# A change to a kernel

A Trainium2 kernel in raw Bass. Each change is traced through the code before it is run; then its result is given, and at the end why.

## The inputs

From the reference program:

~~~python
D_MODEL = 1024
BATCH = 1
SEQ = 256
DEPTH = 2
EPS = 1e-6
D_FF = 2816
CONV_WIDTH = 4
D_RG = D_MODEL // 2
RG_BLOCKS = 8
RG_C = 8.0
ML_HEADS = 4
D_ML = D_MODEL // 2
ML_HEAD_DIM = D_ML // ML_HEADS
ML_CHUNK = 128
D_AB_IN = 2 * D_RG + 4 * D_ML + 2 * ML_HEADS
NSA_HEADS = 16
NSA_GROUPS = 4
NSA_HEAD_DIM = 64
NSA_KV = NSA_GROUPS * NSA_HEAD_DIM
NSA_WIDTH = NSA_HEADS * NSA_HEAD_DIM
CMP_BLOCK = 32
CMP_STRIDE = 16
CMP_HIDDEN = 256
SEL_BLOCK = 64
SEL_TOPN = 8
WINDOW = 256
NSA_QBLOCK = 64
NSA_BRANCHES = 3
D_NSA_IN = NSA_WIDTH + 6 * NSA_KV + NSA_BRANCHES * NSA_HEADS
FORCED_SCORE = 1e6
N_EVEN = (DEPTH + 1) // 2
N_ODD = DEPTH // 2
DEPTH_2 = 1
CTX_LEN = 256
GRID_W = 64
POOL_WINDOWS = (2, 4, 8, 16)
POOL_WIDTH = D_MODEL // 2
POOL_GROUP = POOL_WIDTH // len(POOL_WINDOWS)
RET_HEADS = 4
RET_DK = 128
RET_DV = 256
RET_CHUNK = 128
ROPE_BASE = 10000.0
QK_WIDTH = RET_HEADS * RET_DK
V_WIDTH = RET_HEADS * RET_DV
OFF_POOL = 0
OFF_Q = OFF_POOL + POOL_WIDTH
def setup_inputs(seed=0):
    out = dict(first_inputs(seed))
    for name, value in second_inputs(seed + 1).items():
        if name != "x":
            out[name + "_2"] = value
    return out
def setup_inputs(seed=0):
    import zlib
    import numpy as np
    out = dict(_drawn_inputs(seed))
    spreads = {}
    factors = {'rg_b_r': 27.541,
     'rg_b_i': 8.0,
     'ml_conv_b': 5.144,
     'ml_b_i': 64.0,
     'nsa_pe_k': 8.0,
     'nsa_k_b1': 39.263,
     'nsa_v_b1': 7.943,
     'nsa_b_gate': 4.309,
     'norm_mix_g_2': 7.103,
     'norm_ffn_g_2': 36.376,
     'pool_scale_2': 3.134,
     'ret_norm_g_2': 24.036,
     'final_g_2': 7.757}
    for name, (base, spread) in spreads.items():
        noise = np.random.default_rng([zlib.crc32(name.encode()), seed]).standard_normal(out[name].shape)
        drawn = base * np.exp(spread * noise) if base else spread * noise
        out[name] = __import__('jax').numpy.asarray(drawn.astype(out[name].dtype))
    for name, factor in factors.items():
        out[name] = (out[name] * factor).astype(out[name].dtype)
    return out
~~~

## The kernel

This version passes the check below. Parts that the changes do not touch are left out, as marked.

~~~python
import concourse.bass as bass
from concourse import mybir
import numpy as np
from contextlib import ExitStack
F32 = mybir.dt.float32
F32R = mybir.dt.float32r
F16 = mybir.dt.float16
U32 = mybir.dt.uint32
ALU = mybir.AluOpType
ACT = mybir.ActivationFunctionType
AX = mybir.AxisListType
P = 128
T = 256
# ... lines 14 to 23 left out
CONV = 4
# ... lines 25 to 27 left out
N_CMP = (T - CMP_BLOCK) // CMP_STRIDE + 1
# ... lines 29 to 53 left out
        self.sem, self.base = sem, 0
    def at(self, n):
        return self.sem, n + self.base
class Chain:
    def __init__(self, eng, signal):
        self.eng, self.counter = eng, signal
    def __call__(self, ins):
        self.counter.base += 1
        ins.then_inc(self.counter.sem, 1)
# ... lines 63 to 65 left out
        self.nc, self.tag, self.at, self.end = nc, tag, start, end
# ... lines 67 to 78 left out
class Modulation:
    def __init__(self, kernel):
        self.k = kernel
        self.at = kernel.ring_end + 80384
# ... lines 83 to 88 left out
        self.rows, self.spill = work("rows", 2 * D), work("spill", D)
        self.late = [Arena(kernel.nc, f"modlate{kb}", kernel.ring_end + 1024 * kb, kernel.ring_end + 1024 * (kb + 4))("w", D)
                     for kb in (52, 65, 69, 73)]
        self.late_rows = Arena(kernel.nc, "modlaterows", kernel.ring_end + 48 * 1024, kernel.ring_end + 52 * 1024)("rows", D)
# ... lines 93 to 100 left out
    def cond_rows(self, part):
        return self.late_rows if part == "2B" else self.rows
    def load_rows(self, sp, part):
        rows = self.cond_rows(part)
        if COLUMNS[part][0]:
            sp.wait_ge(*self.summed.at(self.sums(COLUMNS[part][0])))
        sp.dma_start(rows, self.k.dram["cond_rows"][:, 0:rows.shape[1]].partition_broadcast(P).rearrange("p a d -> p (a d)")
                     ).then_inc(self.rows_here.sem, 16)
    def make_rows(self, act, part):
        at = list(COLUMNS).index(part) + 1
# ... lines 111 to 118 left out
    def column(self, dve, n, part):
        rows = self.cond_rows(part)
# ... lines 121 to 123 left out
        for s in range(2 if n < BOTH else 1):
            self.k.nc.vector.tensor_tensor_reduce(self.spill if n < BOTH and s == 0 else self.place(n), self.place(n),
                                                  rows[:, s * D:(s + 1) * D], 1.0, 0.0, ALU.mult, ALU.add,
# ... lines 127 to 152 left out
class Context:
    def __init__(self, kernel):
# ... lines 155 to 158 left out
        self.rows = work("in", TT * D).rearrange("p (t d) -> p t d", t=TT)
# ... lines 160 to 162 left out
        work.at = kernel.ring_end + 80 * 1024
# ... lines 164 to 173 left out
    def sync(self, sp):
        sp.wait_ge(*self.k.added.at(KD))
        sp.dma_start(self.rows, self.k.dram["ctx"].rearrange("(t p) d -> p t d", p=P)).then_inc(self.here.sem, 16)
# ... lines 177 to 181 left out
    def scalar_rows(self, act):
        s_ = self.k.nc.scalar
        act.wait_ge(*self.here.at(16 * 7))
        for t in range(TT):
            s_.activation(self.scaled_rows[:, t, :], self.rows[:, t, :], ACT.Square, accum_out=self.ss[:, t:t + 1]
                          ).then_inc(self.squared.sem, 1)
        act.wait_ge(*self.squared.at(TT))
        s_.activation(self.ss, self.ss, ACT.Sqrt, scale=1.0 / D, bias=self.k.eps).then_inc(self.var.sem, 1)
        act.wait_ge(*self.var.at(2))
        s_.activation(self.scaled_rows[:, 1, :], self.rows[:, 1, :], ACT.Copy, scale=self.ss[:, 1:2]).then_inc(self.scaled.sem, 1)
    def vector_rows(self, dve):
# ... lines 193 to 206 left out
        v_.tensor_scalar(self.scaled_rows[:, 0, :], self.rows[:, 0, :], self.ss[:, 0:1], None, ALU.mult).then_inc(self.scaled.sem, 1)
    def tensor(self, pe):
        pe.wait_ge(*self.scaled.at(TT))
        for k in range(KD):
            for t in range(TT):
                last = self.k.nc.tensor.transpose(self.k.psum[k // 2][:, (k % 2) * T + t * P:(k % 2) * T + (t + 1) * P],
                                                  self.scaled_rows[:, t, k * P:(k + 1) * P], self.k.ident)
# ... lines 214 to 239 left out
class Kernel:
    def __init__(self, nc, dram, out):
# ... lines 242 to 253 left out
        self.ident = keep("ident", P)
# ... lines 255 to 267 left out
        self.first, self.tiles = 0, 0
# ... lines 269 to 308 left out
    def counters(self, *names):
        return [self.counter(n) for n in names]
# ... lines 311 to 313 left out
        at = (n - N_TILES + 4) % RAW * TILE
        return self.raw[:, at:at + TILE]
    def parts(self, n):
        at = (self.highs(n) - (N_TILES - len(WHOLE)) + 1) % SPLIT * TILE
# ... lines 318 to 345 left out
    def make_high(self, act, n, loop=0):
# ... lines 347 to 352 left out
        cut = slice(0, self.width(n))
        self.nc.scalar.activation(self.parts(n)[0][:, cut], self.raw_slot(n)[:, cut], ACT.Copy).then_inc(self.high_done.sem, 1)
    def make_lows(self, pool, used_end):
        end = min(used_end + SPLIT, self.first + self.tiles)
        def low(n, loop=0):
# ... lines 358 to 366 left out
            for at, done in ((0, self.low_begun), (middle, self.low_done)):
                cut = slice(at, at + middle)
# ... lines 369 to 405 left out
    def product(self, out, stationary, moving, start, stop):
        (sh, sl), (mh, ml) = stationary, moving
        mm = self.nc.tensor.matmul
        mm(out, sh, mh, start=start, stop=False)
        mm(out, sh, ml, start=False, stop=False)
        return mm(out, sl, mh, start=False, stop=stop)
# ... lines 412 to 464 left out
    def banked_squares_act(self, act, sq):
        act.wait_ge(*self.xlow.at(KD))
        for b in range(KD // 2):
            ins = self.nc.scalar.activation(sq[:, 2 * b:2 * b + 2, :], self.banked(b), ACT.Square)
        ins.then_inc(self.squared.sem, 1)
# ... lines 470 to 490 left out
    def columns_pe(self, pe, bank, turned):
        pe.wait_ge(*self.root.at(1))
        for t in range(TT):
            last = self.nc.tensor.transpose(self.psum[bank][:, t * P:(t + 1) * P], self.R[:, t * P:(t + 1) * P], self.ident)
# ... lines 495 to 516 left out
    def cols_product(self, pe, g0, tile, actT, kn, b0, ready=None, done=None, banks=None):
        done = done or self.product_done
        for i in range(kn // 2):
# ... lines 520 to 522 left out
            for j in range(KD):
                if banks and i == j % 2 == 0:
                    pe.wait_ge(*banks(j // 2))
                for kk in range(2):
                    at = kk * D + j * P
                    last = self.mm(self.psum[b0 + j // 2][:, (j % 2) * T:(j % 2 + 1) * T],
                                   self.cut(w, slice(None), slice(at, at + P)), self.cut(actT, slice(None), 2 * i + kk),
# ... lines 530 to 535 left out
    def start(self):
        nc, ps = self.nc, self.psum
# ... lines 538 to 544 left out
        def _(sp):
            sp.dma_start(x_in[:, :, 0:512], x[:, :, 0:512]).then_inc(left.sem, 16)
            sp.dma_start(x_in[:, :, 512:], x[:, :, 512:]).then_inc(right.sem, 16)
            sp.dma_start(self.ident, self.dram["ident"]).then_inc(here.sem, 16)
            sp.dma_start(self.gains, self.dram["gains"].rearrange("p (n k) -> p n k", k=KD)).then_inc(here.sem, 16)
            tile = self.dram["stream"][0:1].rearrange("a p n -> p (a n)")
            for k in range(4):
                at = slice(k * 512, (k + 1) * 512)
# ... lines 553 to 563 left out
        def _(pe):
# ... lines 565 to 569 left out
            for b in range(KD // 2):
                if b == 2:
                    pe.wait_ge(*right.at(16))
                for k in (2 * b, 2 * b + 1):
                    for t in range(TT):
                        last = nc.tensor.transpose(ps[4 + b][:, (k % 2) * T + t * P:(k % 2) * T + (t + 1) * P],
                                                   x_in[:, t, k * P:(k + 1) * P], self.ident)
# ... lines 577 to 580 left out
    def ffn(self, g0, gain, part, beside=None, skip=0, early=None):
        nc, ps = self.nc, self.psum
        v_, s_ = nc.vector, nc.scalar
# ... lines 584 to 599 left out
        columns = lambda i: COLUMNS[part][each * (i - i0):each * (i - i0 + 1)] if i >= i0 else ()
# ... lines 601 to 604 left out
        bank = lambda i, up: ps[2 * (i % 2) + up]
# ... lines 606 to 631 left out
        def _(pe):
            def gate_up(i, second, loop):
# ... lines 634 to 638 left out
                for k in range(4):
# ... lines 640 to 651 left out
                    for c in range(4):
                        at = slice(k * 512 + c * P, k * 512 + (c + 1) * P)
# ... lines 654 to 656 left out
            def down(i, loop, start, stop):
# ... lines 658 to 661 left out
                for j in range(KD):
                    for f in range(2):
                        at = slice(f * D + j * P, f * D + (j + 1) * P)
# ... lines 665 to 694 left out
        def _(act):
            if first:
                for b in range(2):
                    self.spread_act(act, gain, (2 * b, 2 * b + 1))
                    for k in (2 * b, 2 * b + 1):
                        act.wait_ge(*(self.first_in[k] if k < 3 else self.loaded[0]).at(16))
                        at = slice(k * 512, (k + 1) * 512)
# ... lines 702 to 704 left out
                for i in (1, 2):
                    act.wait_ge(*self.loaded[i].at(16))
                    for k in range(4):
                        at = slice(k * 512, (k + 1) * 512)
# ... lines 709 to 746 left out
        def _(dve):
            if first:
                high, low = self.parts(g0)
                for b in range(2):
                    self.sum_dve(dve, b)
                    self.low_dve(dve, b, gain)
                    for k in (2 * b, 2 * b + 1):
                        at = slice(k * 512, (k + 1) * 512)
# ... lines 755 to 763 left out
                for i in (1, 2):
                    high, low = self.parts(g0 + i)
                    for k in range(4):
                        at = slice(k * 512, (k + 1) * 512)
# ... lines 768 to 820 left out
    def mm(self, out, lhsT, rhs, start, stop):
        if isinstance(lhsT, (tuple, list)):
            ins = self.product(out, lhsT, rhs, start, stop)
        else:
            ins = self.nc.tensor.matmul(out, lhsT, rhs, start=start, stop=stop)
        if self.owed:
            self.owed -= 1
            ins.then_inc(self.released.sem, 1)
        return ins
# ... lines 830 to 834 left out
    def settle(self, ins):
        if self.owed:
            self.owed -= 1
            ins.then_inc(self.released.sem, 1)
    def stationary_cols(self, out, w, c, actT, fresh=None, rest=None):
        for k in range(KD):
# ... lines 841 to 844 left out
            last = self.mm(out, self.cut(w, slice(None), slice(k * 256 + c * P, k * 256 + (c + 1) * P)),
                           self.cut(actT, slice(None), k), k == 0, k == KD - 1)
        return last
    def moving_cols(self, pe, outs, g0, tile, actT, done, last_use=True, fresh=None, between=None):
        for k in range(KD):
# ... lines 850 to 853 left out
            w = self.cut(self.ring_tile(pe, g0, tile + k // 4, k % 4 < 2), slice(None), slice((k % 4) * 512, (k % 4 + 1) * 512))
            for t in range(TT):
                last = self.mm(outs[t], self.cut(actT, slice(None), k, slice(t * P, (t + 1) * P)), w, k == 0, k == KD - 1)
# ... lines 857 to 860 left out
    def rows_product(self, pe, g0, tile, actT, kn, banks, done):
        for k in range(kn):
            w = self.ring_tile(pe, g0, tile + k // 2)
            for t in range(TT):
                for half in range(2):
                    at = (k % 2) * D + half * 512
                    last = self.mm(self.psum[banks[2 * t + half]][:, :],
                                   self.cut(actT, slice(None), k, slice(t * P, (t + 1) * P)),
                                   self.cut(w, slice(None), slice(at, at + 512)), k == 0, k == kn - 1)
# ... lines 870 to 892 left out
        s_, y = self.nc.scalar, self.lam_work[0]
# ... lines 894 to 922 left out
    def ab(self):
        nc, ps, G = self.nc, self.psum, G_AB
        v_, s_ = nc.vector, nc.scalar
# ... lines 926 to 935 left out
        work.at = self.constants_end
# ... lines 937 to 952 left out
        def over(name, at, n, parts=P, dt=F32):
# ... lines 954 to 966 left out
        done, freed, tapped, conv, z, ifs, rows, silus, gelu = self.counters(
# ... lines 968 to 977 left out
        bank = lambda n: ps[BANK[n]]
# ... lines 979 to 1002 left out
        def _(pe):
# ... lines 1004 to 1011 left out
            def rows_half(n, half, between={}):
# ... lines 1013 to 1015 left out
                for k in range(4 * half, 4 * half + 4):
# ... lines 1017 to 1019 left out
                    for t in range(TT):
                        last = self.mm(bank(n + t)[:, :], self.cut(self.xT, slice(None), k, slice(t * P, (t + 1) * P)),
                                       self.cut(w, slice(None), slice((k % 4) * 512, (k % 4 + 1) * 512)), k == 0, k == KD - 1)
# ... lines 1023 to 1035 left out
            def out_tile(i):
                w = self.ring_tile(pe, G, AB_OUT[i])
                for j in range(KD):
                    for kk in range(2):
                        at = kk * D + j * P
                        k = 2 * i + kk
                        last = self.mm(ps[4 + j // 2][:, (j % 2) * T:(j % 2 + 1) * T], self.cut(w, slice(None), slice(at, at + P)),
# ... lines 1043 to 1052 left out
            for k in range(KD):
                last = self.mm(ps[5][0:36, 0:T], self.cut(wif_parts, slice(None), k), self.cut(self.xT, slice(None), k),
# ... lines 1055 to 1070 left out
            for p in range(4):
# ... lines 1072 to 1074 left out
                for i in range(2):
                    c = 2 * (p % 2) + i
                    last = self.mm(ps[GB[p]][:, i * T:(i + 1) * T], self.cut(w, slice(None), slice((4 * (p // 2) + c) * P,
                                   (4 * (p // 2) + c + 1) * P)), self.cut(xc_parts, slice(None), c), True, True)
# ... lines 1079 to 1084 left out
            for n, rw in enumerate((al, mn)):
                for t in range(TT):
                    last = nc.tensor.transpose(ps[5][:, 8 * n + 4 * t:8 * n + 4 * t + 4], rw[:, t * P:(t + 1) * P], self.ident[0:4, 0:4])
# ... lines 1088 to 1121 left out
            for c in range(4):
                for t in range(TT):
                    last = nc.tensor.transpose(ps[c // 2][:, (c % 2) * T + t * P:(c % 2) * T + (t + 1) * P],
                                               xs[:, t, c * P:(c + 1) * P], self.ident)
# ... lines 1126 to 1132 left out
        def _(act):
# ... lines 1134 to 1148 left out
            for n, row in enumerate((ir, fr)):
                act.wait_ge(*rows.at(n + 1))
# ... lines 1151 to 1167 left out
            for p in range(4):
                act.wait_ge(*gates.at(p + 1))
                for i in range(2):
                    c = 2 * (p % 2) + i
                    ins = s_.activation((r, ig)[p // 2][:, c, :], pair(p)[:, i, :], ACT.Sigmoid, bias=cols[:, p // 2, c:c + 1])
                ins.then_inc(sig.sem, 1)
# ... lines 1174 to 1238 left out
        def _(dve):
# ... lines 1240 to 1250 left out
            def convolve(n):
# ... lines 1252 to 1254 left out
                for j in range(1, CONV):
                    ins = v_.scalar_tensor_tensor(acc if j < CONV - 1 else dst, src[:, j:j + T], taps[:, n, j:j + 1], acc,
                                                  ALU.mult, ALU.add)
                    if j < CONV - 1:
                        link(ins)
                ins.then_inc(conv.sem, 1)
# ... lines 1261 to 1269 left out
            for n, row in enumerate((ir, fr)):
                at = 32 * n
                v_.tensor_tensor(row, ps[5][at:at + 4, 0:T], self.R[at:at + 4, :], ALU.mult).then_inc(rows.sem, 1)
# ... lines 1273 to 1304 left out
            for b in range(2):
                ins = v_.scalar_tensor_tensor(u[:, 2 * b:2 * b + 2, :], u[:, 2 * b:2 * b + 2, :], 1.0, tanh[b],
                                              ALU.add, ALU.mult)
            ins.then_inc(u2.sem, 1)
# ... lines 1309 to 1342 left out
            for t in (1, 0):
                for h in range(4):
                    ins = v_.scalar_tensor_tensor(xs[:, t, h * P:(h + 1) * P], bank(18 + t)[:, h * P:(h + 1) * P],
                                                  rt[:, 4 * t + h:4 * t + h + 1], Hn[:, t, h, 0:128], ALU.mult, ALU.mult)
                ins.then_inc(n3.sem, 1)
# ... lines 1348 to 1371 left out
    def nsa(self):
        nc, ps, G = self.nc, self.psum, G_NSA
        v_, s_ = nc.vector, nc.scalar
# ... lines 1375 to 1379 left out
        qT = work("qT", 8 * T).rearrange("p (c t) -> p c t", c=8)
        kT = [work(f"kT{i}", 2 * T).rearrange("p (c t) -> p c t", c=2) for i in range(2)]
        work.at = self.nsa_small_end
        cneg = work("cneg", 32).rearrange("p (t n) -> p t n", t=TT)
        grow = work("grow", T, parts=48)
        X = [work(f"cmpX{i}", 2 * T).rearrange("p (g u) -> p g u", g=4) for i in range(2)]
# ... lines 1386 to 1392 left out
        kbd = work("kbd", 64).rearrange("p (a b n) -> p a b n", a=2, b=2)
        Vbd = work("Vbd", 2 * 512).rearrange("p (a h d) -> p a h d", a=2, h=8)
        Sc = work("Sc", TT * 256).rearrange("p (t h n) -> p t h n", t=TT, h=16)
        cs = work("cs", 96)
        cPT = work("cPT", 512).rearrange("p (a t) -> p a t", a=2)
        SB = [work(f"SB{i}", 768).rearrange("p (b n) -> p b n", b=2) for i in range(4)]
        PT = [work(f"PT{i}", 768).rearrange("p (b n) -> p b n", b=2) for i in range(2)]
        nm = [work(f"nm{i}", 4) for i in range(4)]
        sums = [work(f"sums{i}", 4) for i in range(4)]
        coef = [work(f"coef{i}", 4) for i in range(4)]
        gw_parts = tuple(work(f"gw{n}", 384, dt=F32R).rearrange("p (k n) -> p k n", k=KD) for n in ("high", "low"))
        grows, gturn, done, fd, z, gsplit, gsum, gated, turned_r, made_r, vdone, vready = self.counters(
            "nsa_gate_rows", "nsa_gates_turned", "nsa_done", "nsa_freed", "nsa_zero", "nsa_gw", "nsa_gates", "nsa_gates_ready",
            "nsa_root_turned", "nsa_root_column", "nsa_v", "nsa_v_ready")
        hdone, hrows, hturn, hready, c2, kready, c4, vbd, cscore, cexp, cpt, cpte, mxs, csum, repl = self.counters(
            "cm_hidden", "cm_rows", "cm_rows_turned", "cm_gelu", "cm_k2", "cm_k", "cm_R", "cm_vbd",
            "cm_scores", "cm_exp", "cm_turned", "cm_PT", "cm_max", "cm_scaled", "cm_repl")
        (sscaled,) = self.counters("at_scaled_dve")
# ... lines 1411 to 1417 stand in the diff
        bank = lambda n: ps[BANK[n]]
        before = lambda n: max([m for m in range(n) if BANK[m] == BANK[n]], default=-1)
        steps = [(c, br) for c in range(8) for br in range(2)]
        NS = len(steps)
        @self.block.sync
        def _(sp):
            self.loads(sp, G + 18)
        @self.block.gpsimd
        def _(pool):
            g_ = nc.gpsimd
            pool.wait_ge(*self.added.at(KD))
            self.clear_retired()
# ... lines 1430 to 1433 left out
            g_.memset(kbd.rearrange("p a b n -> p (a b n)"), 0.0).then_inc(z.sem, 1)
            self.make_lows(pool, G + 2)
            pool.wait_ge(*small.at(16 * 9))
            for i in range(2):
                pool.wait_ge(*fd.at(2 * i + 2))
                for m in range(2):
                    at = pe_[:, 16 * i + 8 * m:16 * i + 8 * m + 8].unsqueeze(1).to_broadcast([P, 64, 8])
                    g_.tensor_tensor(XP[i][m][:, 0:64, :], X[i].rearrange("p g (n j) -> p (g n) j", j=8), at, ALU.add
                                     ).then_inc(positions.sem, 1)
            self.make_lows(pool, G + 12)
            for n in range(NS):
                pool.wait_ge(*scoef.at(n + 1))
                for b, t, cut in ((0, 0, slice(0, P)), (0, 1, slice(P, 384)), (1, 0, slice(0, P))):
# ... lines 1447 to 1451 left out
        def _(pe):
            def project(n):
                if before(n) >= 0:
                    pe.wait_ge(*fd.at(before(n) + 1))
                w = self.ring_tile(pe, G, TILE_OF[n // 2], n % 2 == 0)
                self.stationary_cols(bank(n)[:, 0:T], w, n % 2, self.xT, pe if n == 0 else None,
                                     lambda: self.ring_tile(pe, G, TILE_OF[n // 2])).then_inc(done.sem, 1)
                if n % 2:
                    self.give_back(TILE_OF[n // 2])
            def hidden():
                for jj in range(16):
                    for i in range(2):
# ... lines 1464 to 1466 left out
                        last = self.mm(ps[5][64 * i:64 * i + 64, 0:256], blk, w[:, at:at + 256], jj == 0, jj == 15)
# ... lines 1468 to 1471 left out
            for n in range(8):
                project(n)
# ... lines 1474 to 1479 left out
            project(8)
            project(9)
            pe.wait_ge(*made_r.at(1))
            pe.wait_ge(*gsplit.at(2))
            for k in range(KD):
                last = self.mm(ps[4][0:48, 0:T], self.cut(gw_parts, slice(None), k), self.cut(self.xT, slice(None), k),
# ... lines 1486 to 1489 left out
            pe.wait_ge(*positions.at(4))
            hidden()
            project(10)
            pe.wait_ge(*grows.at(1))
            for t in range(TT):
                last = nc.tensor.transpose(ps[4][:, T + t * 48:T + (t + 1) * 48], grow[:, t * P:(t + 1) * P], self.ident[0:48, 0:48])
            last.then_inc(gturn.sem, 1)
            pe.wait_ge(*fd.at(7))
            pe.wait_ge(*hrows.at(1))
            for hc in range(2):
                last = nc.tensor.transpose(ps[7][:, hc * P:(hc + 1) * P], hrow[:, hc * P:(hc + 1) * P], self.ident)
            last.then_inc(hturn.sem, 1)
            project(11)
            pe.wait_ge(*hready.at(1))
            pe.wait_ge(*fd.at(6))
            for hc in range(2):
                last = self.mm(ps[6][:, 256:320], w2[:, hc, 0:128], hid[0][:, hc, :, :].rearrange("p g n -> p (g n)"),
                               hc == 0, hc == 1)
            last.then_inc(c2.sem, 1)
# ... lines 1509 to 1521 stand in the diff
                for hc in range(2):
                    rep = hidR[:, a, hc, :, :].rearrange("p r n -> p (r n)")
                    last = self.mm(ps[6][:, a * 64:(a + 1) * 64], rep, w2[:, hc, 128:192], hc == 0, hc == 1)
            last.then_inc(c4.sem, 1)
            project(15)
            def scores(n):
                c, br = steps[n]
                if n:
                    pe.wait_ge(*masked.at(n))
                else:
                    pe.wait_ge(*fd.at(16))
                    pe.wait_ge(*csum.at(1))
                for t in range(TT):
                    for b in range(2):
                        rows = slice(64 * b, 64 * b + 64)
                        last = nc.tensor.matmul(ps[4 + b][:, 0:P] if t == 0 else ps[4 + b][:, P:384],
                                                qT[rows, c, t * P:(t + 1) * P], kT[br][rows, c // 4, 0:(t + 1) * P],
                                                start=True, stop=True)
                last.then_inc(sco.sem, 1)
            def compressed_turn():
                pe.wait_ge(*csum.at(1))
                pe.wait_ge(*hready.at(2))
                for a in range(2):
                    for t in range(TT):
                        last = nc.tensor.transpose(ps[7][:, (2 * a + t) * P:(2 * a + t + 1) * P],
                                                   Sc[:, t, 8 * a:8 * a + 8, :].rearrange("p h n -> p (h n)"), self.ident)
# ... lines 1548 to 1551 left out
            def turn(n):
                pe.wait_ge(*sscale.at(n + 1))
                pe.wait_ge(*sscaled.at(n + 1))
                if n:
                    pe.wait_ge(*spa.at(n))
                    pe.wait_ge(*spd.at(n))
                else:
                    pe.wait_ge(*cpte.at(1))
                    pe.wait_ge(*vbd.at(2))
                for b in range(2):
                    for j in range(3):
# ... lines 1563 to 1577 stand in the diff
                    for b in range(2):
                        col = br * 256 + (2 * (c // 4) + b) * 64
                        last = nc.tensor.matmul(o[64 * b:64 * b + 64, t * P:T], vv[:, t, col:col + 64],
                                                PT[n % 2][:, b, 0:T] if t == 0 else PT[n % 2][:, b, T:384],
                                                start=False, stop=True, skip_group_check=True)
                last.then_inc(spv.sem, 1)
            for n in range(3, NS + 4):
                if n < NS:
# ... lines 1586 to 1591 stand in the diff
        @self.block.scalar
        def _(act):
            self.spread_act(act, gain)
            act.wait_ge(*small.at(16 * 9))
            s_.activation(gw_parts[0], gw, ACT.Copy).then_inc(gsplit.sem, 1)
            self.make_high(act, G + 2)
            self.banked_squares_act(act, sq)
            self.make_high(act, G + 3)
            self.root_act(act, 4)
            for n in (4, 9, 10):
                self.make_high(act, G + n)
# ... lines 1603 to 1609 left out
            for i in range(2):
                for hc in range(2):
                    at = P * hc + 64 * i
                    ins = s_.activation(hid[i][:, hc, :, 0:N_CMP],
                                        ps[7][:, at:at + 64].rearrange("p (g n) -> p g n", g=4)[:, :, 0:N_CMP],
                                        ACT.Gelu_apprx_tanh, bias=b1[:, 2 * i + hc:2 * i + hc + 1])
                ins.then_inc(hready.sem, 1)
            self.make_high(act, G + 11)
            act.wait_ge(*c2.at(1))
            for b in range(2):
                half = slice(64 * b, 64 * b + 64)
                s_.activation(kbd[half, :, b, :], ps[6][half, 256:320].rearrange("p (a b n) -> p a b n", a=2, b=2)[:, :, b, :],
                              ACT.Copy).then_inc(kready.sem, 1)
            act.wait_ge(*hready.at(2))
# ... lines 1624 to 1629 stand in the diff
            act.wait_ge(*mxs.at(1))
            s_.activation(ps[5][:, :], ps[5][:, :], ACT.Exp, scale=SC).then_inc(cexp.sem, 1)
            self.make_high(act, G + 13)
            self.make_high(act, G + 14)
            def exps(n):
                act.wait_ge(*masked.at(n + 1))
                if n >= 4:
                    act.wait_ge(*scoef.at(n - 3))
                for b in range(2):
                    for t, cut in enumerate((slice(0, P), slice(P, 384))):
                        w = SB[n % 4][:, b, cut]
# ... lines 1641 to 1646 left out
            s_.activation(cPT.rearrange("p a t -> p (a t)"), ps[7][:, :], ACT.Copy).then_inc(cpte.sem, 1)
            exps(2)
            act.wait_ge(*made_r.at(1))
            for t in range(TT):
                act.wait_ge(*vdone.at(t + 1))
                s_.activation(vv[:, t, :], ps[1 + t][:, :], ACT.Copy, scale=self.rcol[:, t:t + 1]).then_inc(vready.sem, 1)
# ... lines 1653 to 1672 left out
        def _(dve):
# ... lines 1674 to 1681 left out
            def unit(n):
                dve.wait_ge(*done.at(n + 1))
                b = bank(n)
                if n < 4:
                    for h in range(2):
                        rows = slice(64 * h, 64 * h + 64)
                        for odd in range(2):
                            ins = v_.tensor_tensor(X[n // 2][64 * odd:64 * odd + 64, 2 * (n % 2) + h, :], b[rows, odd:T:2],
                                                   self.R[rows, odd:T:2], ALU.mult)
                else:
                    o = qT[:, n - 4, :] if n < 12 else kT[(n - 12) // 2][:, n % 2, :]
                    ins = v_.tensor_tensor(o, b[:, 0:T], self.R, ALU.mult)
                ins.then_inc(fd.sem, 1)
# ... lines 1695 to 1703 left out
            for t in range(TT):
                ins = v_.scalar_tensor_tensor(gates[:, t, :, :].rearrange("p h b -> p (h b)"), ps[4][:, T + t * 48:T + (t + 1) * 48],
                                              self.rcol[:, t:t + 1], gb, ALU.mult, ALU.add)
            ins.then_inc(gated.sem, 1)
# ... lines 1708 to 1734 left out
            v_.tensor_tensor(Sc.rearrange("p t h n -> p (t h) n"), flat, co.unsqueeze(2).to_broadcast([P, 32, 16]), ALU.mult
# ... lines 1736 to 1739 left out
            for a in range(2):
                v_.tensor_tensor(Vbd[:, a, :, :], ps[6][:, a * 64:(a + 1) * 64].unsqueeze(1).to_broadcast([P, 8, 64]),
                                 blocks.unsqueeze(2).to_broadcast([P, 8, 64]), ALU.mult).then_inc(vbd.sem, 1)
            def coefs(n):
                c, br = steps[n]
# ... lines 1745 to 1749 left out
                v_.tensor_tensor(o, o, gates[:, :, 2 * c:2 * c + 2, 1 + br], ALU.mult).then_inc(scoef.sem, 1)
# ... lines 1751 to 1758 left out
            for n in range(NS + 3):
                if n < NS:
# ... lines 1761 to 1764 left out
                    for b in range(2):
                        for t, cut in enumerate((slice(0, P), slice(P, 384))):
# ... lines 1767 to 1800 left out
    def settle_pace(self, out):
        square = self.ident.bitcast(F16)[:, 0:P]
        for _ in range(2):
            self.nc.tensor.matmul(out, square, square, start=True, stop=True)
    def gate_row(self, part, banks):
        for k in range(KD):
            last = self.nc.tensor.matmul(self.psum[banks[k // 4]][:, (k % 4) * P:(k % 4 + 1) * P],
                                         self.modT[:, 8 * part + k, 0:1].to_broadcast([P, P]), self.ident,
                                         start=True, stop=True)
        return last
    def second(self):
        nc, ps, G = self.nc, self.psum, G_SECOND
        v_, s_ = nc.vector, nc.scalar
        self.begin_stage()
        KS = RET_DK ** -0.5
        c = self.context
        def at(name, kb, cols, dt=F32):
            return Arena(nc, f"mix2_{name}", self.ring_end + 1024 * kb - 64 * (kb >= 16), self.keep)(name, cols, dt=dt)
# ... lines 1819 to 1822 left out
        rows_ = at("rows", 12, 512).rearrange("p (s t) -> p s t", s=2)
# ... lines 1824 to 1842 left out
        S = at("S", 72, 2048).rearrange("p (s h e) -> p s h e", s=2, h=4)
# ... lines 1844 to 1852 left out
        both, shaped, lgy, lge, lgr = self.counters("s2_root_both", "s2_shaped", "s2_lgy", "s2_lge", "s2_lg")
# ... lines 1854 to 1874 left out
        def _(pe):
# ... lines 1876 to 1894 left out
            def scores(h):
# ... lines 1896 to 1899 left out
                for m in range(TT):
                    last = self.mm(ps[4 + h % 2][:, m * T:(m + 1) * T], qkT[:, 4 + h, m * P:(m + 1) * P], qkT[:, h, :], True, True)
                last.then_inc(sc_.sem, 1)
            def retained(h):
# ... lines 1904 to 1909 left out
                for t in range(TT):
                    o = ps[6 + h % 2][:, t * T:(t + 1) * T]
                    for m in range(TT):
                        self.mm(o, PTb[:, h % 2, m, t * P:(t + 1) * P], vn[:, m, h * 256:(h + 1) * 256], m == 0, False)
                    for s in range(2):
                        last = self.mm(o, qd[:, s, h, t * P:(t + 1) * P], S[:, s, h, :], False, s == 1)
# ... lines 1916 to 1922 left out
            for s in range(2):
                for h in range(4):
                    pe.wait_ge(*kw.at(8 * s + 2 * h + 2))
                    for t in range(TT):
                        last = self.mm(ps[4 + 2 * s + h // 2][:, (h % 2) * T:(h % 2 + 1) * T], kcw[:, s, h, t, :],
# ... lines 1928 to 1933 left out
            for n in range(2):
                for h in range(4):
                    for t in range(TT):
                        last = nc.tensor.transpose(ps[4 + 2 * n + h // 2][:, (h % 2) * T + t * P:(h % 2) * T + (t + 1) * P],
                                                   qkn[:, t, n * 512 + h * P:n * 512 + (h + 1) * P], self.ident)
# ... lines 1939 to 1958 left out
            for g in range(4):
                for s in range(TT):
                    last = self.mm(ps[4 + g // 2][:, (g % 2) * T:(g % 2 + 1) * T], pn[:, s, g * P:(g + 1) * P],
# ... lines 1962 to 1969 left out
            for g in range(4):
                last = self.mm(ps[6 + g // 2][:, (g % 2) * T:(g % 2 + 1) * T], w[:, g * P:(g + 1) * P], dT[:, g, :], True, True)
# ... lines 1972 to 1976 left out
            for k in range(KD):
                if k in (4, 6):
                    pe.wait_ge(*plow.at(k - 2))
                for t in range(TT):
                    last = nc.tensor.transpose(ps[4 + k // 2][:, (k % 2) * T + t * P:(k % 2) * T + (t + 1) * P],
                                               yflat[:, t, k * P:(k + 1) * P], self.ident)
# ... lines 1983 to 1996 left out
        def _(act):
# ... lines 1998 to 2000 left out
            def evict(n):
                v, b, who = units[n]
                for t in range(TT):
                    act.wait_ge(*done.at(2 * n + t + 1))
                    src, half = ps[(2 * n + t) % 4][:, :], slice(((b + 1) % 2) * 512, ((b + 1) % 2) * 512 + 512)
                    if b == 0:
                        ins = s_.activation(pn[:, t, :], src, ACT.Copy)
                    elif b == 1:
                        ins = s_.activation(qkn[:, t, 0:512], src, ACT.Copy)
                    elif b == 2:
                        ins = s_.activation(kc[:, t, :] if who == "c" else qkn[:, t, 512:], src, ACT.Copy, scale=KS)
                    else:
                        ins = s_.activation((vc if who == "c" else vn)[:, t, half], src, ACT.Copy)
                    ins.then_inc(freed.sem, 1)
# ... lines 2015 to 2023 left out
            for k in range(KD):
                ins = s_.activation(sq2[:, k, :], self.x[:, k, :], ACT.Square, scale=self.gains[:, 8, k:k + 1])
            ins.then_inc(self.squared.sem, 1)
# ... lines 2027 to 2133 left out
        def _(dve):
# ... lines 2135 to 2173 left out
            for t in range(TT):
# ... lines 2175 to 2181 left out
                ins = v_.tensor_tensor(hi, rc_, rd_, ALU.add)
                if t == 0:
                    link(ins)
            ins.then_inc(roped.sem, 2)
# ... lines 2186 to 2268 left out
    def peer(self):
        nc, ps, G, mod = self.nc, self.psum, G_PEER, self.modulation
        v_, s_, g_ = nc.vector, nc.scalar, nc.gpsimd
# ... lines 2272 to 2291 left out
        A = Arena(nc, "peerA", a_at, self.keep)("A", N * T).rearrange("p (n t) -> p n t", t=T)
        last_tile = Arena(nc, "peerL", a_at, self.keep)("last", 2 * D, dt=F32R).rearrange("p (s n) -> p s n", s=2)
        halves_of = lambda m, part: last_tile[:, part, :] if m == 2 * N - 1 else (high, low)[part][:, m % 2, :]
        at = lambda name, kb, cols: Arena(nc, f"peerT_{name}", self.ring_end + 1024 * kb - 64 * (kb >= 16), self.keep)(name, cols)
        keys = at("keys", 0, TILE)
        mod.rows = [at(f"row{i}", 8 + 2 * i, 512) for i in range(2)]
# ... lines 2298 to 2300 left out
        qT = at("qT", 16, 16 * T).rearrange("p (c t) -> p c t", c=16)
# ... lines 2302 to 2333 left out
        PIECES = [(0, slice(0, 512)), (0, slice(512, 1024)), (1, slice(0, 512)), (1, slice(512, 768)), (1, slice(768, 1024))]
# ... lines 2335 to 2345 left out
        def _(sp):
# ... lines 2347 to 2352 left out
            for m in range(2 * N):
                if m >= 3:
                    sp.wait_ge(*made_low.at(2 * (m - 3) + 2))
                half = slice(0, D) if m < N else slice(D, 2 * D)
# ... lines 2357 to 2370 left out
        def _(pool):
            self.make_lows(pool, N_TILES)
            for m, h in ((m, h) for m in range(2 * N) for h in range(2)):
                if m < 2 * N - 1:
                    cut = slice(h * 512, (h + 1) * 512)
# ... lines 2376 to 2383 left out
        def _(pe):
            def scores(b):
# ... lines 2386 to 2388 left out
                for t in range(TT):
                    for j in range(4):
                        c = 4 * b + j
                        last = self.mm(ps[4 + 2 * (b % 2) + t][:, j * P:(j + 1) * P], qT[:, c, t * P:(t + 1) * P],
# ... lines 2393 to 2434 left out
            for k in range(KD):
                pe.wait_ge(*xlow.at(k + 1))
                for n in range(2):
                    last = self.mm(ps[n][:, 0:T], self.cut(w, slice(None), slice(k * 256 + n * P, k * 256 + (n + 1) * P)),
                                   self.cut(self.xT, slice(None), k), k == 0, k == KD - 1)
# ... lines 2440 to 2442 left out
            for i in range(2):
                mod.turn(pe, i, ps[6 + i], mod.rows[i])
# ... lines 2445 to 2457 left out
            for n in range(N):
# ... lines 2459 to 2461 left out
                if n == TURN_AT:
                    pe.wait_ge(*tk3.at(1))
                    for t in range(TT):
                        for b, src in enumerate((weight, i1, i2)):
                            rows = src.rearrange("p (t r) k -> p t (r k)", t=TT)[:, t]
                            last = nc.tensor.transpose(ps[2 + b // 2][:, (b % 2) * T + t * P:(b % 2) * T + (t + 1) * P],
                                                       rows, self.ident)
# ... lines 2469 to 2481 left out
                if n == X_AT:
                    for t in range(TT):
                        for k in range(KD):
                            last = nc.tensor.transpose(ps[4 + 2 * t + k // 4][:, (k % 4) * P:(k % 4 + 1) * P],
                                                       self.x[:, k, t * P:(t + 1) * P], self.ident)
# ... lines 2487 to 2504 left out
        def _(act):
# ... lines 2506 to 2511 left out
            def split(m, h):
# ... lines 2513 to 2519 left out
                cut = slice(h * 512, (h + 1) * 512)
                s_.activation(halves_of(m, 0)[:, cut], xraw[:, m % 3, cut], ACT.Copy).then_inc(made_high.sem, 1)
            def gelu(n):
                act.wait_ge(*used.at(2 * n + 2))
                w = weighted(n)
                if w:
                    ins = s_.activation(ps[n % 2][:, 0:w], ps[n % 2][:, 0:w], ACT.Gelu)
                if w < T:
                    ins = s_.activation(A[:, n, w:], ps[n % 2][:, w:T], ACT.Gelu)
                ins.then_inc(gelued.sem, 1)
# ... lines 2530 to 2554 left out
            mod.row(act, ps[6], mod.rows[0])
# ... lines 2556 to 2559 left out
            mod.row(act, ps[7], mod.rows[1])
            self.make_high(act, G_QUERY + 2)
            for n in range(16):
                act.wait_ge(*done.at(n + 1))
                s_.activation(qT[:, n, :], ps[n % 4][:, 0:T], ACT.Copy).then_inc(freed.sem, 1)
# ... lines 2565 to 2637 left out
        def _(dve):
            link = Chain(dve, self.dve_chain)
            def top16(rows, src, spare, values, index):
                n0 = rows[0]
                for r in rows:
                    last = v_.max(values[:, r, 0:8], src[:, r - n0, :])
                link(last)
                for r in rows:
                    last = v_.max_index(index[:, r, 0:8], values[:, r, 0:8], src[:, r - n0, :])
                for r in rows:
                    last = v_.match_replace(spare[:, r - n0, :], values[:, r, 0:8], src[:, r - n0, :], -3.0e38)
                link(last)
                for r in rows:
                    last = v_.max(values[:, r, 8:16], spare[:, r - n0, :])
                link(last)
                for r in rows:
                    last = v_.max_index(index[:, r, 8:16], values[:, r, 8:16], spare[:, r - n0, :])
                link(last)
            def unit_rows(q):
                o = slice(4 * (q % 4), 4 * (q % 4) + 4)
# ... lines 2658 to 2699 left out
            for b in range(4):
                r = slice(4 * b, 4 * b + 4)
# ... lines 2702 to 2770 left out
            for h in range(2):
                m, cut = 2 * N - 1, slice(h * 512, (h + 1) * 512)
# ... lines 2773 to 2783 left out
            def mean(t):
                i = 2 * t
                dve.wait_ge(*tailed.at(i + 2))
                add = v_.scalar_tensor_tensor(squares[:, i:i + 1], squares[:, i:i + 1], EPS, squares[:, i + 1:i + 2], ALU.add, ALU.add)
                if t:
                    link(add)
                    dve.wait_ge(*tailed.at(5))
                    add = v_.tensor_tensor(squares[:, i:i + 1], squares[:, i:i + 1], squares[:, 4:5], ALU.add)
# ... lines 2792 to 2809 left out
    k.tiles = tiles
# ... lines 2811 to 2837 left out
    tiles = []
    downs = rows_tiles(w_down)
    for i in range(FFN_GROUPS):
        both = np.concatenate([w_gu[:, 256 * i:256 * (i + 1)], w_gu[:, D_FF + 256 * i:D_FF + 256 * (i + 1)]], 1)
# ... lines 2842 to 2852 left out
def nsa_q_order():
    order = []
    for c in range(8):
        for g in (2 * (c // 4), 2 * (c // 4) + 1):
            head = 4 * g + c % 4
            order += list(range(head * NSA_DH, (head + 1) * NSA_DH))
    return order
def layout(x, ffn1_norm, ffn1_w_gu, ffn1_w_down, mix_norm, ffn2_norm, ffn2_w_gu, ffn2_w_down, ab_w_in,
# ... lines 2861 to 2866 left out
    tiles = ffn_tiles(ffn1_w_gu[0], ffn1_w_down[0])
# ... lines 2868 to 2939 left out
    rows = T // 64
    row, col = np.repeat(np.arange(rows, dtype=np.float32), 64), np.tile(np.arange(64, dtype=np.float32), rows)
# ... lines 2942 to 2957 left out
    return dict(
        x=x[0], stream=stream, experts=experts, ident=np.eye(P, dtype=np.float32), gains=gains,
# ... lines 2960 to 2983 left out
~~~

## The check

Each version is built for the chip and then run in the instruction-level simulator with its race detector on. The run must end, and the outputs must be finite and agree with the reference within bounds. A version can fail by a data race, a semaphore race, a deadlock, NaN or inf, wrong values, a read of memory that it has not written, or a refusal by the build. The simulator fills memory that was never written with NaN and refuses most reads of bytes that still belong to an earlier tile.

## Change 1, to the kernel above

~~~diff
--- before.py
+++ after.py
@@ -1411,7 +1411,8 @@
         sco, masked, sexp, scoef, sscale, stn, spa, spd, spv, ohigh, olow = self.counters(
             "at_scores", "at_masked", "at_exp", "at_coef", "at_scaled", "at_turned", "at_PT_act", "at_PT_dve", "at_values",
             "at_o_high", "at_o_low")
-        positions, = self.counters("nsa_positions")
+        positions, cfirst, ckeys, crows = self.counters("nsa_positions", "cm_first_values", "cm_key_rows", "cm_score_rows")
+        Srows = Sc.rearrange("p t h n -> p (t h n)")
         gain = self.gains[:, 4, :]
         TILE_OF = [0, 1, 2, 3, 4, 9, 10, 11]
         BANK = [0, 1, 2, 3, 5, 6, 7] + [n % 4 for n in range(11)]
@@ -1509,13 +1510,18 @@
             project(12)
             pe.wait_ge(*kready.at(2))
             pe.wait_ge(*fd.at(12))
+            for a in range(2):
+                for j in range(4):
+                    last = self.mm(ps[5][32 * j:32 * j + 32, a * T:(a + 1) * T],
+                                   kbd[:, a, :, :].rearrange("p b n -> p (b n)"), qT[:, 4 * a + j, :], True, True)
+            last.then_inc(ckeys.sem, 1)
+            project(13)
+            pe.wait_ge(*crows.at(1))
             for t in range(TT):
-                for c in range(8):
-                    at = t * 256 + c * 32
-                    last = self.mm(ps[5][:, at:at + 32], qT[:, c, t * P:(t + 1) * P],
-                                   kbd[:, c // 4, :, :].rearrange("p b n -> p (b n)"), True, True)
+                for a in range(2):
+                    last = nc.tensor.transpose(ps[5][:, (2 * t + a) * P:(2 * t + a + 1) * P],
+                                               Srows[:, a * T + t * P:a * T + (t + 1) * P], self.ident)
             last.then_inc(cscore.sem, 1)
-            project(13)
             project(14)
             pe.wait_ge(*repl.at(2))
             for a in range(2):
@@ -1563,15 +1569,23 @@
                         last = nc.tensor.transpose(ps[6 + b][:, j * P:(j + 1) * P], SB[n % 4][:, b, j * P:(j + 1) * P], self.ident)
                         self.settle(last)
                 last.then_inc(stn.sem, 1)
+            def compressed_values():
+                pe.wait_ge(*vbd.at(2))
+                pe.wait_ge(*vready.at(2))
+                for order in ((0, 2, 5, 7), (1, 3, 4, 6)):
+                    if order[0]:
+                        pe.wait_ge(*cfirst.at(4))
+                    for c in order:
+                        a, j = c // 4, c % 4
+                        rows = slice(32 * j, 32 * j + 32)
+                        ins = nc.tensor.matmul(ps[c // 2][:, (c % 2) * T:(c % 2 + 1) * T],
+                                               Vbd[rows, a, 2 * j:2 * j + 2, :].rearrange("p h d -> p (h d)"),
+                                               cPT[rows, a, :], start=not order[0], stop=True, skip_group_check=True)
+                        if not order[0]:
+                            ins.then_inc(cfirst.sem, 1)
             def values(n):
                 c, br = steps[n]
                 o = ps[c // 2][:, (c % 2) * T:(c % 2 + 1) * T]
-                if n == 0:
-                    pe.wait_ge(*vbd.at(2))
-                    pe.wait_ge(*vready.at(2))
-                if br == 0:
-                    nc.tensor.matmul(o, Vbd[:, c // 4, 2 * (c % 4):2 * (c % 4) + 2, :].rearrange("p h d -> p (h d)"),
-                                     cPT[:, c // 4, :], start=c % 2 == 0, stop=True, skip_group_check=True)
                 pe.wait_ge(*spa.at(n + 1))
                 pe.wait_ge(*spd.at(n + 1))
                 for t in range(TT):
@@ -1586,6 +1600,8 @@
                     scores(n)
                 if n < NS + 3:
                     turn(n - 3)
+                if n == 4:
+                    compressed_values()
                 if n >= 4:
                     values(n - 4)
             self.cols_product(pe, G, 14, self.xT, KD, 4, olow)
@@ -1624,6 +1640,8 @@
             for a in range(2):
                 both = hid[1][:, :, 2 * a:2 * a + 2, :].rearrange("p c b n -> p c (b n)")
                 s_.activation(hidR[:, a], both.unsqueeze(2).to_broadcast([P, 2, 4, 32]), ACT.Copy).then_inc(repl.sem, 1)
+            act.wait_ge(*ckeys.at(1))
+            s_.activation(Srows, ps[5][:, :], ACT.Copy).then_inc(crows.sem, 1)
             act.wait_ge(*gated.at(1))
             s_.activation(g2, g2, ACT.Sigmoid).then_inc(gated.sem, 1)
             self.make_high(act, G + 12)
~~~

### Trace

1. The hunks, in order.
- Hunk 1 adds the counters `cfirst`, `ckeys` and `crows`, and `Srows`, a flat [128, 512] view of `Sc`.
- Hunk 2 (PE) swaps the score operands: eight matmuls into `ps[5][32j:32j+32, a*T:(a+1)*T]`, then `ckeys`, `project(13)` moved up, a wait on `crows`, four transposes of `Srows` into `ps[5]`, and `cscore`.
- Hunk 3 (PE) moves the compressed value matmul and its waits on `vbd` and `vready` out of `values` into `compressed_values`. It uses 32-partition operands, banks 0 to 3, `cfirst` and a new `start` pattern.
- Hunk 4 calls it at n == 4.
- Hunk 5 (ACT) waits on `ckeys`, copies `ps[5]` to `Srows` and raises `crows`.

2. Are the new score matmuls legal and complete? The stationary operand `kbd[:, a]` is [128, 32] and the moving operand `qT[:, 4a+j, :]` is [128, 256]. Each output is 32 partitions by 256 columns.
- (a=0, j=0): partitions 0-31, columns 0-255.
- (0, 3): partitions 96-127, columns 0-255.
- (1, 3): partitions 96-127, columns 256-511.

The Trainium skill, "TensorE: Matmul & The Clock Gate", allows tile positions at 0, 32, 64 and 96, with the column taken from the output's start partition. All eight pass `True, True`, so cleared written-bits harm nothing, and together they cover the whole bank. `kbd` is covered by `kready.at(2)`. The `qT` chunks 0 to 7 come from units 4 to 11, covered by `fd.at(12)`.

3. Is bank 5 free at that point? The new matmuls stand behind the same waits as the old ones. PE had already passed `hrows.at(1)`, which follows the evacuation of the `hidden()` rows; its increment is left out. Unit 4 (BANK[4] = 5) lies inside `fd.at(12)`. All eight matmuls contract over 128 partitions, so they share one row tile.

4. Is the layout preserved? The old layout put token tile t, chunk c, entry m at column 256t + 32c + m. Now partition 32j+m, column 256a+token holds chunk 4a+j. The transpose for (t, a) reads `Srows[:, 256a+128t : +128]` and writes columns 128(2t+a) + 32j + m = 256t + 32(4a+j) + m.
- (t=0, a=1, j=2): column 192, chunk 6, old column 6·32 = 192.
- (1, 1, 3): column 480, old column 256 + 224 = 480.

The two layouts agree.

5. Is the round trip ordered? `ckeys` is attached to the last matmul, and matmuls complete in program order. ACT's copy waits on `ckeys.at(1)` and carries `crows`. The transposes that overwrite bank 5 and read `Srows` wait on `crows.at(1)`. Between the two, `project(13)` writes BANK[13] = 6 % 4 = 2, a different bank from the one ACT reads.

6. Does `Srows` clash with `Sc`? The vector write of `Sc` multiplies `flat`, the exponentials. These follow `mxs`, which follows `cscore`, raised by the last transpose. The vector waits are left out, but they already had to order `flat` after the scores, and that chain now passes through the `Srows` reads. `Sc` is a named region of the `work` arena; the arena's placement lines are left out. The ACT neighbour before the copy writes `hidR` and the one after writes `g2`, so neither touches these bytes.

7. Can the new waits form a cycle? ACT reaches `ckeys.at(1)` after raising `kready` twice, `repl` twice and `make_high(G + 11)`.
- `ckeys` needs `kready`, `fd.at(12)` and `project(12)`, with tile TILE_OF[6] = 10. ACT makes the highs for tiles 4, 9 and 10 earlier.
- `project(13)` also uses tile 10 and waits on `fd.at(10)` (`before(13)` = 9).
- `project(14)` needs tile 11, made before the copy.
- ACT's Sigmoid on `g2` now comes after the copy. If DVE waited for `gated.at(2)` before unit 11, the version would hang. The order of the vector lines is left out. The printed uses of `gates` lie in the scaling after the exponentials and in `coefs`, both later than `cscore`.

The printed lines show no cycle.

8. Do the 32-row value matmuls give the same sums? The old matmul contracted all 128 partitions of `Vbd[:, a, 2j:2j+2, :]`. `Vbd` is the bank 6 product multiplied by `blocks`, broadcast over d. `cPT[:, a, :]` comes from transposing `Sc[:, t, 8a:8a+8, :]`, so partition 16h+n belongs to head slot h. Slots 2j and 2j+1 occupy partitions 32j to 32j+31. The old form is correct only if `blocks` keeps column h to partitions 16h to 16h+15, so the dropped rows contributed zeros. Both operands start at partition 32j, as the tile position requires.

9. Written-bits per bank. Round one has `order[0]` = 0, so `start` is True:
- c=0: bank 0, columns 0-255, row tile 0.
- c=2: bank 1, columns 0-255, row tile 64.
- c=5: bank 2, columns 256-511, row tile 32.
- c=7: bank 3, columns 256-511, row tile 96.

Round two has `start` False:
- c=1: bank 0, upper half.
- c=3: bank 1, upper half.
- c=4: bank 2, lower half.
- c=6: bank 3, lower half.

The Trainium skill, "PSUM — Partial Sum Buffer", states that a first matmul clears the bits of the whole bank on the quadrants it writes, and that a later matmul overwrites where the bit is clear. The outputs span 128 partitions, so round two overwrites and sets its own bits. `values` then accumulates with `start=False`. `scores` restarts only banks 4 and 5, and `turn` writes banks 6 and 7.

10. Can two row tiles meet in one bank? The same page warns that different row tiles must not write one bank at once. Each round uses four distinct banks. Bank 0 sees tile 0 and then tile 32, and `pe.wait_ge(*cfirst.at(4))` separates them. All four increments come from round one, so the count 4 is reached only one way.

11. The neighbour after round two is `values(0)`, a 128-row matmul into bank 0, columns 0-255. Round two wrote bank 0 with c=1 from tile 32, and three matmuls into other banks lie between. `spa.at(1)` and `spd.at(1)` do not depend on round two. The old code issued a full-row matmul here. Now a 32-row tile precedes a full-row one that also needs rows 32-63, so the two share array rows and are not separate row tiles of one tiling mode. The measured collision concerns tiles of one mode. This pair has queue order only and remains the weakest spot.

12. Banks 0 to 3 are now all written at n == 4. Previously bank 3 was first written at step 12. Their earlier readers are the projection units, covered by `fd.at(16)` in `scores(0)`, and the `vv` copies from banks 1 and 2, covered by `vready.at(2)`, which moved with the block. `cPT` is covered by `cpte.at(1)` in `turn(0)` at n == 3. `values(0)` still follows both moved waits.

13. Weighing. Layout, written-bits and counts agree, and no printed line gives a certain fault. The riskiest new access is the second row tile in each of banks 0 to 3, closed by `pe.wait_ge(*cfirst.at(4))`. Smaller doubts remain over a bank conflict at step 11 and a refusal of tiles at partition 96. The version is expected to pass.

Verdict before the run: it passes the check (chance of passing: 66 in 100).

### Result

The version passed the check. It also gave the right result on a Trainium2 chip.

## Why change 1 passed

A near version failed with a data race:

~~~text
PsumBankConflict: PSUM bank conflict (core 0): PE WRITE(bank0) and the earlier PE WRITE(bank0) both use PSUM bank 0, partitions 0-31, and nothing orders them: the earlier instruction is PE instruction #6104 and engine PE is only synchronized with PE instructions through #6093. PSUM collision: two Tensor Engine matmuls from different row tiles (stationary operands at SBUF partitions 0 and 32, tiling mode 32x128) write the same PSUM bank quadrant (partitions 0-127 and 0-127) without ordering. The PE array runs different row tiles of one tiling mode concurrently; on trn2 this is NRT error 1004 (PSUM_COLLISION) at 4 or more fp32 columns per matmul and silently wrong sums at 1-2 columns.
[cut]
~~~

From that version to this one:

~~~diff
--- before.py
+++ after.py
@@ -1412,5 +1412,5 @@
             "at_scores", "at_masked", "at_exp", "at_coef", "at_scaled", "at_turned", "at_PT_act", "at_PT_dve", "at_values",
             "at_o_high", "at_o_low")
-        positions, ckeys, crows = self.counters("nsa_positions", "cm_key_rows", "cm_score_rows")
+        positions, cfirst, ckeys, crows = self.counters("nsa_positions", "cm_first_values", "cm_key_rows", "cm_score_rows")
         Srows = Sc.rearrange("p t h n -> p (t h n)")
         gain = self.gains[:, 4, :]
@@ -1573,10 +1573,15 @@
                 pe.wait_ge(*vbd.at(2))
                 pe.wait_ge(*vready.at(2))
-                for a in range(2):
-                    for j in range(4):
-                        c, rows = 4 * a + j, slice(32 * j, 32 * j + 32)
-                        last = nc.tensor.matmul(ps[c // 2][:, (c % 2) * T:(c % 2 + 1) * T],
-                                                Vbd[rows, a, 2 * j:2 * j + 2, :].rearrange("p h d -> p (h d)"),
-                                                cPT[rows, a, :], start=c % 2 == 0, stop=True, skip_group_check=True)
+                for order in ((0, 2, 5, 7), (1, 3, 4, 6)):
+                    if order[0]:
+                        pe.wait_ge(*cfirst.at(4))
+                    for c in order:
+                        a, j = c // 4, c % 4
+                        rows = slice(32 * j, 32 * j + 32)
+                        ins = nc.tensor.matmul(ps[c // 2][:, (c % 2) * T:(c % 2 + 1) * T],
+                                               Vbd[rows, a, 2 * j:2 * j + 2, :].rearrange("p h d -> p (h d)"),
+                                               cPT[rows, a, :], start=not order[0], stop=True, skip_group_check=True)
+                        if not order[0]:
+                            ins.then_inc(cfirst.sem, 1)
             def values(n):
                 c, br = steps[n]
~~~

The place most exposed is `compressed_values`, where 32-partition slices `rows = slice(32 * j, 32 * j + 32)` of `Vbd` and `cPT` make the matmuls row tiles, and each of banks 0 to 3 receives two different ones. The rule comes from the Trainium skill, "PSUM — Partial Sum Buffer": different row tiles must not write one bank at the same time, and software has to order them. The message states the same rule.

The near version looped `for j in range(4)` with no wait. There c=0 (partitions 0-31) and c=1 (partitions 32-63) both wrote `ps[0]` back to back, matching the message's bank 0 and stationary operands at partitions 0 and 32. The passing kernel wrote the same columns with 128-partition operands, one row tile, so queue order protected it.

This version issues (0, 2, 5, 7) into banks 0, 1, 2, 3, each carrying `ins.then_inc(cfirst.sem, 1)`, and holds (1, 3, 4, 6) behind `pe.wait_ge(*cfirst.at(4))`. The count 4 needs all four completions. The reordering also needed `start=not order[0]`: in banks 2 and 3 the odd chunks 5 and 7 now come first, so they clear the written-bits and chunks 4 and 6 overwrite.

The trace in hindsight. Step 10 decided it, with step 9's table of banks and row tiles. One sentence of step 7 is false: the printed scaling after the exponentials multiplies `flat` by `co` and does not name `gates`. The printed lines of `nsa` that name `gates` are the vector write that raises `gated` and the product in `coefs`. This did not affect the verdict.

The result settles three doubts. The full-row `values(0)` matmul after the 32-row tile in bank 0 (step 11) raised no conflict in the simulator, and the chip run was right. Tiles at partition 96 were accepted by the build. The possible cycle through `gated` (step 7) did not occur.

Steps 3, 6 and 7 rested on left-out lines: the `hrows` increment, the arena placement and the vector order. Step 8 inferred the contents of `blocks` from the old code being correct. Step 11's argument about shared array rows was a guess; the message speaks only of row tiles of one tiling mode.

To carry over. When a 128-partition matmul is cut into 32-partition row tiles, list the PSUM bank and row tile of each matmul and check that a completion wait or an explicit drain separates two tiles sharing a bank and quadrant. After reordering, check that the first matmul issued in each bank and quadrant is the one with `start` set.
